# A change to a kernel

A Trainium2 kernel in raw Bass for eight cores. Each change is traced through the code before it is run; then its result is given, and at the end why.

## The inputs

From the reference program:

~~~python
D_MODEL = 1024
BATCH = 2
SEQ = 8192
DEPTH = 1
HEAD_DIM = 64
N_Q_HEADS = D_MODEL // HEAD_DIM
N_KV_HEADS = N_Q_HEADS // 8
GROUP = N_Q_HEADS // N_KV_HEADS
WINDOW = 128
BLOCK = 128
ATTN_WIDTH = N_Q_HEADS * HEAD_DIM
KV_WIDTH = N_KV_HEADS * HEAD_DIM
CONV_WIDTH = D_MODEL
CONV_K = 3
N_BRANCH = 2
D_FF = -(-8 * D_MODEL // (3 * 256)) * 256
IN_WIDTH = ATTN_WIDTH + 2 * KV_WIDTH + 3 * CONV_WIDTH + N_BRANCH * D_MODEL
N_MOD = 6
EPS = 1e-6
kernel_name = "hybrid_swa_sink_shortconv_gated_merge_adaln_block"
def setup_inputs(seed: int = 0) -> dict:
    key = jax.random.key(seed)
    ks = jax.random.split(key, 16)
    f32 = jnp.float32
    nrm = lambda k, shape, s: jax.random.normal(k, shape, f32) * s
    return {
        "x": nrm(ks[0], (BATCH, SEQ, D_MODEL), 1.0),
        "c": nrm(ks[1], (BATCH, D_MODEL), 1.0),
        "w_ada": nrm(ks[2], (DEPTH, D_MODEL, N_MOD * D_MODEL), D_MODEL ** -0.5),
        "b_ada": nrm(ks[3], (DEPTH, N_MOD * D_MODEL), 0.02),
        "g_mix": 1.0 + nrm(ks[4], (DEPTH, D_MODEL), 0.02),
        "w_in": nrm(ks[5], (DEPTH, D_MODEL, IN_WIDTH), D_MODEL ** -0.5),
        "b_in": nrm(ks[6], (DEPTH, IN_WIDTH), 0.02),
        "sinks": nrm(ks[7], (DEPTH, N_Q_HEADS), 0.5),
        "conv_w": nrm(ks[8], (DEPTH, CONV_K, CONV_WIDTH), CONV_K ** -0.5),
        "w_out": nrm(ks[9], (DEPTH, D_MODEL, D_MODEL), D_MODEL ** -0.5),
        "g_ffn": 1.0 + nrm(ks[10], (DEPTH, D_MODEL), 0.02),
        "w_ffn_in": nrm(ks[11], (DEPTH, D_MODEL, 2 * D_FF), D_MODEL ** -0.5),
        "w_ffn_out": nrm(ks[12], (DEPTH, D_FF, D_MODEL), D_FF ** -0.5),
        "g_final": 1.0 + nrm(ks[13], (D_MODEL,), 0.02),
    }
~~~

## The kernel

This version passes the check below. Parts that the changes do not touch are left out, as marked.

~~~python
import contextlib
import numpy as np
import concourse.bass as bass
import concourse.mybir as mybir
from concourse.bass_utils import run_bass_kernel_spmd
F32 = mybir.dt.float32
BF16 = mybir.dt.bfloat16
AF = mybir.ActivationFunctionType
ALU = mybir.AluOpType
AX = mybir.AxisListType
D = 1024
NT = 2048
NTH = NT + 128
DFF = 2816
NFC = 22
FGROUPS = [list(range(0, 8)), list(range(8, 15)), list(range(15, 22))]
NZ = 50
EPS = 1e-6
NCORES = 8
CW = 410
NCST = 163
class Op:
    __slots__ = ("eng", "fns", "deps", "cost", "prio", "dma", "nbytes", "idx", "sem", "value", "need",
                 "start", "end", "clock", "left", "users", "lat")
class Prog:
    ENGS = ("pe", "act", "dve", "pool", "sp")
    WINDOW = 0.25
    def __init__(self):
        self.ops = []
        self.segs = {}
        self.prio = 0.0
        self.sem_prev = {}
    def _touch(self, space, lo, hi):
        segs = self.segs.setdefault(space, [])
        out = []
        i = 0
        n = len(segs)
        a, b = 0, n
        while a < b:
            m = (a + b) // 2
            if segs[m][1] <= lo:
                a = m + 1
            else:
                b = m
        i = a
        pos = lo
        new = []
        j = i
        while j < n and segs[j][0] < hi:
            s = segs[j]
            if s[0] > pos:
                g = [pos, s[0], None, []]
                new.append(g)
                out.append(g)
                pos = s[0]
            if s[0] < pos:
                new.append([s[0], pos, s[2], list(s[3])])
                s = [pos, s[1], s[2], s[3]]
            if s[1] > hi:
                mid = [s[0], hi, s[2], list(s[3])]
                new.append(mid)
                out.append(mid)
                new.append([hi, s[1], s[2], s[3]])
                pos = hi
            else:
                new.append(s)
                out.append(s)
                pos = s[1]
            j += 1
        if pos < hi:
            g = [pos, hi, None, []]
            new.append(g)
            out.append(g)
        segs[i:j] = new
        return out
    def op(self, eng, fns, reads=(), writes=(), cost=0.3, dma=None, nbytes=0, prio=None, after=(), lat=0.0):
        o = Op()
        o.eng, o.cost, o.dma, o.nbytes, o.lat = eng, cost, dma, nbytes, lat
        o.fns = fns if isinstance(fns, list) else [fns]
        o.idx = len(self.ops)
        o.prio = self.prio if prio is None else prio
        o.deps = {}
        o.need = False
        for iv in reads:
            for s in self._touch(*iv):
                if s[2] is not None:
                    o.deps[s[2].idx] = "raw"
                s[3].append(o)
        for iv in writes:
            for s in self._touch(*iv):
                if s[2] is not None:
                    o.deps.setdefault(s[2].idx, "waw")
                for rd in s[3]:
                    if rd is not o:
                        o.deps.setdefault(rd.idx, "war")
                s[2] = o
                s[3] = []
        for p in after:
            o.deps.setdefault(p.idx, "raw")
        if dma is not None:
            if dma in self.sem_prev:
                o.deps[self.sem_prev[dma].idx] = "raw"
            self.sem_prev[dma] = o
        o.deps.pop(o.idx, None)
        self.ops.append(o)
        return o
    def schedule(self):
        ops = self.ops
        for o in ops:
            o.users = []
        for o in ops:
            o.left = len(o.deps)
            for d in o.deps:
                ops[d].users.append(o)
# ... lines 115 to 123 left out
        while done < len(ops):
# ... lines 125 to 151 left out
            else:
                o.end = free[e]
            done += 1
            for u in o.users:
                kind = u.deps[o.idx]
                if u.eng == e and o.dma is None:
                    r = o.end if (e == "pe" or kind == "war") else o.end + 0.06
                else:
                    r = o.end + (0.25 if e == "pe" else 0.12)
                u.value = None
                if u.left == len(u.deps):
                    u.start = 0.0
                u.start = max(u.start, r)
                u.left -= 1
                if u.left == 0:
                    ready[u.eng].append(u)
        self.order = order
        return order
    def link(self):
        ops = self.ops
        for o in ops:
            for d, kind in o.deps.items():
                p = ops[d]
                if p.dma is None and o.dma is None and p.eng == o.eng and (p.eng == "pe" or kind == "war"):
                    continue
                p.need = True
# ... lines 178 to 193 left out
        total = len(ops)
# ... lines 195 to 225 left out
        self.waits = waits
    def replay(self, eng, engine, sems):
        for o in self.order[eng]:
            for s, v in self.waits[o.idx].items():
                engine.wait_ge(sems[s], v)
            ins = None
            for fn in o.fns:
                ins = fn(engine)
            if o.dma is not None:
                ins.then_inc(sems[o.dma], 16)
            elif o.need:
                ins.then_inc(sems[eng], 1)
class Buf:
    def __init__(self, nc, name, offset, n, dt):
        self.t = nc.alloc_sbuf_tensor_at(name, [128, n], dt, offset=offset)
        self.at, self.n = offset, n
        self.es = 4 if dt == F32 else 2
    def __getitem__(self, ab):
        a, b = ab
        return self.t[:, a:b]
    def iv(self, a=0, b=None):
        b = self.n if b is None else b
        return ("s", self.at + a * self.es, self.at + b * self.es)
def act_us(n, ptr=1):
    return 0.17 + 0.09 * ptr + n * 0.000833
def dve_us(n, rate=1.0, psum=False):
    return (0.21 if psum else 0.17) + n * 0.00104 / rate
def pool_us(n):
    return 0.15 + n * 0.0023
MM = 0.2158
def build_program():
    nc = bass.Bass("TRN2", target_bir_lowering=False)
    P = Prog()
    def din(name, shape):
        return nc.dram_tensor(name, list(shape), F32, kind="ExternalInput").ap()
    xt_d = din("xt", [4, 128, 4096])
# ... lines 262 to 270 left out
    mscr_d = nc.dram_tensor("mscr", [4, 4, 1024], F32, kind="Internal").ap()
    out_d = nc.dram_tensor("out", [4, 128, 4096], F32, kind="ExternalOutput").ap()
    base = 16512
    A_X = base
    A_H = A_X + 65536
    A_MG = A_H + 34816
    A_K = A_MG + 32768
    A_V = A_K + 4352
    A_WS = A_V + 4352
    A_AT = A_WS + 16384
    A_C = A_AT + 48384
    def buf(name, at, n, dt):
        return Buf(nc, name, at, n, dt)
    X = buf("xres", A_X, 16384, F32)
    H = buf("h", A_H, 8 * NTH, BF16)
    MG = buf("mg", A_MG, 16384, BF16)
    KT = buf("kT", A_K, NTH, BF16)
    VS = buf("vS", A_V, NTH, BF16)
    WS = buf("ws", A_WS, 8192, BF16)
    QT = buf("qT", A_AT, 2048, BF16)
    U = buf("u", A_AT + 4096, 2052, F32)
    CV = buf("cv", A_AT + 12320, 2048, F32)
    TA = buf("ta", A_AT + 20512, 2048, F32)
    CX = buf("cx", A_AT + 28704, 820, F32)
    TG = buf("tg", A_AT + 32000, 1024, F32)
    RD = buf("rden", A_AT + 36096, 512, F32)
    NR = buf("nrm", A_AT + 38144, 768, F32)
    PT = buf("pT", A_AT + 41216, 3072, BF16)
    VT = buf("vT", A_AT + 47360, 512, BF16)
    XH = buf("xh", A_AT, 1024, F32)
    XN0 = buf("xn0", A_AT + 12320, 4096, BF16)
    XNH = buf("xnH", A_AT + 20512, 1024, BF16)
    XN = buf("xn", A_MG + 4096, 4096, BF16)
    WA = [buf("wadaA", A_MG, 8192, BF16), buf("wadaB", A_MG + 16384, 8192, BF16)]
    MROW = buf("mrow", A_MG + 12288, 1024, F32)
    FS = buf("fws", A_AT + 12320, 8192, BF16)
    SQ = buf("sq", A_AT + 28704, 1536, F32)
    ACC = buf("acc", A_AT, 1024, F32)
    RS = buf("rs", A_AT + 4096, 2048, F32)
    SG = buf("sg", A_AT + 41216, 1536, BF16)
    FO = buf("fwo", A_WS, 8192, BF16)
    F2 = buf("fws2", A_K, 4096, BF16)
    F3 = buf("fws3", A_AT + 34848, 2048, BF16)
    at = A_C
    places = {}
    for name, n, dt in (("cst", NCST, F32), ("mask", 896, BF16), ("onesf", 128, F32), ("onesb", 64, BF16),
                        ("scf", 8, F32), ("scb", 8, BF16), ("screp", 256, BF16), ("esink", 8, F32), ("hb", NZ, F32),
                        ("modc", 48, F32), ("a1", 8, F32), ("a2", 8, F32), ("ga1", 8, F32), ("eps", 1, F32),
# ... lines 319 to 322 left out
    CST, MASK, ONESF, ONESB = places["cst"], places["mask"], places["onesf"], places["onesb"]
    SCF, SCB, SCREP, ESINK, HB = places["scf"], places["scb"], places["screp"], places["esink"], places["hb"]
    MODC, A1, A2, GA1, EPSC, MC4 = places["modc"], places["a1"], places["a2"], places["ga1"], places["eps"], places["mc4"]
    SS, RSTD, IDENT = places["ss"], places["rstd"], places["ident"]
    O_C, O_BADA, O_GMIX, O_GFFN, O_GFIN, O_BIN, O_SINK, O_CONV, O_FLAG = 0, 8, 56, 64, 72, 80, 130, 138, 162
    def cst(o, n=1):
        return CST[o, o + n]
    cst_iv = CST.iv()
    es = contextlib.ExitStack()
    with es:
        psum = es.enter_context(nc.psum_tensor("psum", [128, 4096], F32))
        def bank(b, n=1):
            return psum[:, b * 512:(b + n) * 512]
        def pv_(b, n=1):
            return ("p", b, b + n)
        banks = [0, 1, 2, 3]
        rot = [0]
        def nb():
            rot[0] += 1
            return banks[rot[0] % len(banks)]
        def h_iv(col, n):
            return [H.iv(k * NTH + col, k * NTH + col + n) for k in range(8)]
        def hk(k, col, n):
            return H[k * NTH + col, k * NTH + col + n]
        h3 = H.t[:].rearrange("p (k t) -> p k t", k=8)
        P.prio = 0
        P.op("sp", lambda e: e.dma_start(out=CST.t[:], in_=cst_d), writes=[cst_iv], dma="d_cst", cost=0.1, nbytes=83000)
        P.op("pool", lambda e: e.dma_start(out=IDENT.t[:], in_=msk_d[:, 896:1024]), writes=[IDENT.iv()], dma="d_id", cost=0.6, nbytes=65536)
        def load_x(tt, src, after=()):
            last = None
            for q in range(2):
                a = tt * 4096 + q * 2048
                last = P.op("sp", lambda e, a=a, q=q: e.dma_start(out=X[a, a + 2048], in_=src[tt, :, q * 2048:(q + 1) * 2048]),
                     writes=[X.iv(a, a + 2048)], dma=f"d_x{tt}{q}", cost=0.1, nbytes=1048576, after=after)
            return last
        load_x(0, xtok_d)
        P.op("sp", lambda e: e.dma_start(out=XH.t[:], in_=xhalo_d), writes=[XH.iv()], dma="d_xh", cost=0.1, nbytes=524288)
        def load_wada(v, st, parts=4, after=()):
            w = 8192 // parts
            out = []
            for q in range(parts):
                out.append(P.op("pool", lambda e, q=q: e.dma_start(out=st[q * w, (q + 1) * w], in_=wada_d[v, :, q * w:(q + 1) * w]),
                                writes=[st.iv(q * w, (q + 1) * w)], dma=f"d_wa{st.at}_{q}", cost=0.7, nbytes=4194304 // parts, after=after))
            return out
        load_wada(1, WA[0])
        wa_parts = load_wada(0, WA[1])
        zsrc = {}
        for zi in range(NZ):
            zsrc[zi] = (win_d, zi)
        for co in range(8):
            zsrc[NZ + co] = (wout_d, co)
        zloaded = set()
        def load_z(zi, after=()):
            if zi in zloaded or zi not in zsrc:
                return
# ... lines 378 to 390 left out
        load_x(3, xtok_d, after=(x2,))
        P.op("dve", lambda e: e.memset(EPSC.t[:], EPS), writes=[EPSC.iv()], cost=0.1)
        P.op("dve", lambda e: e.memset(ONESF.t[:], 1.0), writes=[ONESF.iv()], cost=0.2)
        P.op("dve", lambda e: e.memset(ONESB.t[:], 1.0), writes=[ONESB.iv()], cost=0.2)
        P.op("act", lambda e: e.activation(out=SCF.t[:], in_=cst(O_C, 8), func=AF.Silu), reads=[cst_iv], writes=[SCF.iv()], cost=1.5)
        P.op("dve", lambda e: e.tensor_copy(out=SCB.t[:], in_=SCF.t[:]), reads=[SCF.iv()], writes=[SCB.iv()], cost=0.17)
        P.op("dve", lambda e: e.tensor_copy(out=SCREP.t[:].rearrange("p (k n) -> p k n", k=8),
                                            in_=SCF.t[:].rearrange("p (k o) -> p k o", o=1).to_broadcast([128, 8, 32])),
             reads=[SCF.iv()], writes=[SCREP.iv()], cost=0.5)
        P.op("dve", lambda e: e.tensor_scalar(out=HB.t[:], in0=cst(O_BIN, NZ), scalar1=0.5, scalar2=None, op0=ALU.mult),
             reads=[cst_iv], writes=[HB.iv()], cost=0.2)
        P.op("act", lambda e: e.activation(out=ESINK.t[:], in_=cst(O_SINK, 8), func=AF.Exp), reads=[cst_iv], writes=[ESINK.iv()], cost=1.5)
        def rstd_of(total, n, sd):
            b = nb()
            P.op("pe", [lambda e: e.matmul(bank(b)[:, 0:n], lhsT=ONESF.t[:], rhs=total[0][total[1], total[1] + n], start=True, stop=True)],
                 reads=[ONESF.iv(), total[0].iv(total[1], total[1] + n)], writes=[pv_(b)], cost=4 * n / 2400 + 0.2)
            d, o = sd
            P.op("act", lambda e: e.activation(out=d[o, o + n], in_=bank(b)[:, 0:n], func=AF.Sqrt, bias=EPSC.t[:], scale=1.0 / D),
                 reads=[pv_(b), EPSC.iv()], writes=[d.iv(o, o + n)], cost=act_us(n))
            P.op("dve", lambda e: e.reciprocal(out=d[o + n, o + 2 * n], in_=d[o, o + n]),
                 reads=[d.iv(o, o + n)], writes=[d.iv(o + n, o + 2 * n)], cost=0.1 + n * 0.0066)
        def scaled(src, a, n, rs, hcol, eng):
            d, o = rs
            P.op(eng, lambda e: e.tensor_tensor(out=h3[:, :, hcol:hcol + n], in0=src[a, a + 8 * n].rearrange("p (k t) -> p k t", k=8),
                                                in1=d[o, o + n].rearrange("p (o t) -> p o t", o=1).to_broadcast([128, 8, n]), op=ALU.mult),
                 reads=[src.iv(a, a + 8 * n), d.iv(o, o + n)], writes=h_iv(hcol, n),
                 cost=dve_us(8 * n) if eng == "dve" else pool_us(8 * n))
        def affine(hcol, n, acol, shcol, ivs):
            for k in range(8):
                P.op("dve", lambda e, k=k: e.tensor_scalar(out=hk(k, hcol, n), in0=hk(k, hcol, n), scalar1=acol[:, k:k + 1],
                                                           scalar2=shcol[:, k:k + 1], op0=ALU.mult, op1=ALU.add),
                     reads=ivs + [H.iv(k * NTH + hcol, k * NTH + hcol + n)], writes=[H.iv(k * NTH + hcol, k * NTH + hcol + n)],
                     cost=dve_us(n, 4))
        def stats(src, a, nblk, s0, out):
            for i in range(nblk):
                P.op("act", lambda e, i=i: e.activation(out=out[i * 1024, (i + 1) * 1024], in_=src[a + i * 1024, a + (i + 1) * 1024],
                                                        func=AF.Square, accum_out=SS[s0 + i, s0 + i + 1]),
                     reads=[src.iv(a + i * 1024, a + (i + 1) * 1024)], writes=[out.iv(i * 1024, (i + 1) * 1024), SS.iv(s0 + i, s0 + i + 1)],
                     cost=1.24)
        def roots(s0, n):
            P.op("act", lambda e: e.activation(out=RSTD[s0, s0 + n], in_=SS[s0, s0 + n], func=AF.Sqrt, bias=EPSC.t[:], scale=1.0 / D),
                 reads=[SS.iv(s0, s0 + n), EPSC.iv()], writes=[RSTD.iv(s0, s0 + n)], cost=1.6)
            P.op("dve", lambda e: e.reciprocal(out=RSTD[s0, s0 + n], in_=RSTD[s0, s0 + n]),
                 reads=[RSTD.iv(s0, s0 + n)], writes=[RSTD.iv(s0, s0 + n)], cost=0.16)
        def scale(src, a, nblk, s0, out, engs):
            for i in range(nblk):
                io = dict(reads=[src.iv(a + i * 1024, a + (i + 1) * 1024), RSTD.iv(s0 + i, s0 + i + 1)],
                          writes=[out.iv(i * 1024, (i + 1) * 1024)])
                if engs[i] == "act":
                    P.op("act", lambda e, i=i: e.activation(out=out[i * 1024, (i + 1) * 1024], in_=src[a + i * 1024, a + (i + 1) * 1024],
                                                            func=AF.Copy, scale=RSTD[s0 + i, s0 + i + 1]), cost=1.15, **io)
                else:
                    P.op("dve", lambda e, i=i: e.tensor_scalar(out=out[i * 1024, (i + 1) * 1024], in0=src[a + i * 1024, a + (i + 1) * 1024],
                                                               scalar1=RSTD[s0 + i, s0 + i + 1], scalar2=None, op0=ALU.mult), cost=0.75, **io)
        def turn(xn, nblk, hcol, bks, engs):
            n = nblk * 128
            per = 1024 // n
            for g in range(8 // per):
                b = bks[g] if bks else nb()
                tp = bank(b).bitcast(BF16)
                P.op("pe", [lambda e, j=j, i=i, g=g, tp=tp: e.transpose(tp[:, j * n + i * 128:j * n + (i + 1) * 128],
                                                                 xn[i * 1024 + (g * per + j) * 128, i * 1024 + (g * per + j + 1) * 128],
                                                                 IDENT.t[:]) for j in range(per) for i in range(nblk)],
                     reads=[xn.iv(), IDENT.iv()], writes=[pv_(b)], cost=0.105 * per * nblk)
                for j in range(per):
                    k = g * per + j
                    io = dict(reads=[pv_(b), A1.iv(), MODC.iv(0, 8)], writes=[H.iv(k * NTH + hcol, k * NTH + hcol + n)])
                    src = tp[:, j * n:(j + 1) * n]
                    if engs[g % len(engs)] == "act":
                        P.op("act", lambda e, k=k, src=src: e.activation(out=hk(k, hcol, n), in_=src, func=AF.Identity,
                                                                         bias=MODC[k, k + 1], scale=A1[k, k + 1]), cost=act_us(n), **io)
                    else:
                        P.op("dve", lambda e, k=k, src=src: e.tensor_scalar(out=hk(k, hcol, n), in0=src, scalar1=A1[k, k + 1],
                                                                            scalar2=MODC[k, k + 1], op0=ALU.mult, op1=ALU.add),
                             cost=dve_us(n, 1, True), **io)
        def prep(tt):
            stats(X, tt * 4096, 4, 1 + 4 * tt, XN)
            roots(1 + 4 * tt, 4)
            scale(X, tt * 4096, 4, 1 + 4 * tt, XN, ("act", "dve", "act", "dve"))
        def turned(tt):
            turn(XN, 4, 128 + 512 * tt, None, ("dve",))
        stats(X, 0, 4, 1, XN0)
        stats(XH, 0, 1, 0, XNH)
        roots(0, 5)
        scale(X, 0, 4, 1, XN0, ("dve", "act", "dve", "dve"))
        scale(XH, 0, 1, 0, XNH, ("act",))
        def mods_cols(v, st, half):
            b = nb()
            for k in range(8):
                P.op("pe", [lambda e, k=k, j=j: e.matmul(bank(b)[:, j:j + 1], lhsT=st[k * 1024 + j * 128, k * 1024 + (j + 1) * 128],
                                                         rhs=SCB[k, k + 1], start=(k == 0 and j == 0), stop=(k == 7 and j == 7),
                                                         skip_group_check=True) for j in range(8)],
                     reads=[st.iv(k * 1024, (k + 1) * 1024), SCB.iv()], writes=[pv_(b)], cost=0.8)
            P.op("dve", lambda e: e.tensor_tensor(out=MODC[v * 8, v * 8 + 8], in0=bank(b)[:, 0:8], in1=cst(O_BADA + 8 * v, 8), op=ALU.add),
                 reads=[pv_(b), cst_iv], writes=[MODC.iv(v * 8, v * 8 + 8)], cost=0.2)
        mods_cols(1, WA[0], 0)
        P.op("dve", lambda e: e.scalar_tensor_tensor(out=A1.t[:], in0=MODC[8, 16], scalar=1.0, in1=cst(O_GMIX, 8), op0=ALU.add, op1=ALU.mult),
             reads=[MODC.iv(8, 16), cst_iv], writes=[A1.iv()], cost=0.2)
        mods_cols(0, WA[1], 0)
        turn(XN0, 4, 128, (4, 5, 6, 7), ("dve", "act"))
        turn(XNH, 1, 0, None, ("act", "dve"))
        uses = {zi: 4 for zi in range(NZ + 8)}
        for zi in [0, 1] + [2 + 6 * c + which for c in range(8) for which in (2, 3)]:
            uses[zi] = 5
        def used(zi):
            uses[zi] -= 1
            if uses[zi] == 0:
                load_z(zi + 8)
        def group(zi, col, n):
# ... lines 500 to 505 left out
            return b
        def bias(zi):
            return cst(O_BIN + zi)
        def k_tile(col, n):
# ... lines 510 to 524 left out
        def k_v(tt):
            k_tile(128 + 512 * tt, 512)
            v_tile(128 + 512 * tt, 512)
        def ZB(c, which):
            return 2 + 6 * c + which
        Q_, GA_, CX_, CC_, CB_, GC_ = range(6)
        marks = []
# ... lines 532 to 592 left out
        def kbs(s):
            return [kb for kb in (2 * s - 1, 2 * s) if kb <= 15]
# ... lines 595 to 620 left out
        def pv(c, s, o):
            def part(kb, bk, c0, w, p0, start):
                out = []
                for den in (0, 256):
# ... lines 625 to 631 left out
            def ivs(kb):
                return [VS.iv((kb + 1) * 128, (kb + 2) * 128), ONESB.iv(), PT.iv(o, o + 1024)]
# ... lines 634 to 658 left out
        def merge(c, i):
            a = 256 * i
            no = (i % 3) * 256
            m0 = c * 2048 + a
            P.op("pool", lambda e: e.tensor_tensor(out=MG[m0, m0 + 256], in0=NR[no, no + 256], in1=CV[a, a + 256], op=ALU.add),
                 reads=[NR.iv(no, no + 256), CV.iv(a, a + 256)], writes=[MG.iv(m0, m0 + 256)], cost=pool_us(256))
        def mods_rows(slot, v):
            load_wada(v, WA[1], 2, after=(marks[-1],))
            for hf in range(2):
                b = nb()
                P.op("pe", [lambda e, i=i, q=q, b=b, hf=hf: e.matmul(bank(b)[32 * q:32 * q + 32, :], lhsT=SCREP[(4 * i + q) * 32, (4 * i + q + 1) * 32],
                                                         rhs=WA[1][(4 * i + q) * 1024 + hf * 512, (4 * i + q) * 1024 + hf * 512 + 512],
                                                         start=(i == 0), stop=(i == 1), skip_group_check=True, tile_position=(0, 32 * q))
                            for i in range(2) for q in range(4)],
                     reads=[WA[1].iv(), SCREP.iv()], writes=[pv_(b)], cost=0.8)
                P.op("act", lambda e, hf=hf, b=b: e.activation(out=MROW[hf * 512, hf * 512 + 512], in_=bank(b), func=AF.Copy),
                     reads=[pv_(b)], writes=[MROW.iv(hf * 512, hf * 512 + 512)], cost=act_us(512, 0))
            dv = ("d", slot, slot + 1)
            P.op("sp", lambda e: e.dma_start(out=mscr_d[slot], in_=MROW.t[0:128:32, :]), reads=[MROW.iv()], writes=[dv],
                 dma="d_mr", cost=0.1, nbytes=16384)
            mo = slot * 32
            P.op("sp", lambda e: e.dma_start(out=MC4[mo, mo + 32].rearrange("p (q j) -> p q j", q=4),
                                             in_=mscr_d[slot].rearrange("q (j p) -> p q j", p=128),
                                             allow_slow_non_contiguous=True),
                 reads=[dv], writes=[MC4.iv(mo, mo + 32)], dma="d_mc", cost=0.1, nbytes=600000)
            P.op("dve", lambda e: e.tensor_reduce(out=MODC[v * 8, v * 8 + 8], in_=MC4[mo, mo + 32].rearrange("p (q j) -> p j q", q=4),
                                                  axis=AX.X, op=ALU.add),
                 reads=[MC4.iv(mo, mo + 32)], writes=[MODC.iv(v * 8, v * 8 + 8)], cost=0.2)
            P.op("dve", lambda e: e.tensor_tensor(out=MODC[v * 8, v * 8 + 8], in0=MODC[v * 8, v * 8 + 8], in1=cst(O_BADA + 8 * v, 8), op=ALU.add),
                 reads=[MODC.iv(v * 8, v * 8 + 8), cst_iv], writes=[MODC.iv(v * 8, v * 8 + 8)], cost=0.2)
            if v == 4:
                P.op("dve", lambda e: e.scalar_tensor_tensor(out=A2.t[:], in0=MODC[32, 40], scalar=1.0, in1=cst(O_GFFN, 8),
                                                             op0=ALU.add, op1=ALU.mult),
                     reads=[MODC.iv(32, 40), cst_iv], writes=[A2.iv()], cost=0.2)
            if v == 2:
                P.op("dve", lambda e: e.tensor_scalar(out=GA1.t[:], in0=MODC[16, 24], scalar1=0.5, scalar2=None, op0=ALU.mult),
                     reads=[MODC.iv(16, 24)], writes=[GA1.iv()], cost=0.2)
        pos = [100.0]
        def step_pos(n=1):
            pos[0] += n
            P.prio = pos[0]
# ... lines 700 to 708 left out
        def attn(c, s):
            o = scores(c, s)
            pv(c, s, o)
        for c in range(8):
            conv_done.clear()
            if c == 0:
# ... lines 715 to 718 left out
                for t in range(4):
# ... lines 720 to 727 left out
                    if t > 0:
                        seq += conv[max(2, cut[t - 1]):cut[t]]
                seq += conv[cut[3]:cut[4]]
            else:
                seq = [lambda t=t: q_tile(c, t) for t in range(4)] + [lambda t=t: ga_tile(c, t) for t in range(4)] + conv_seq(c, False)
            n = len(seq)
            first = n - 18
            steps = 0
            for i, f in enumerate(seq):
                step_pos()
                f()
                if c == 3 and i < 4:
                    load_x(i, xt_d, after=(marks[-1],))
                if c in (1, 2) and i == 2:
                    mods_rows(2 * (c - 1), (3, 4, 2, 5)[2 * (c - 1)])
                if c in (1, 2) and i == 14:
                    mods_rows(2 * (c - 1) + 1, (3, 4, 2, 5)[2 * (c - 1) + 1])
                if i >= first and steps < 9 and (i - first) % 2 == 1:
                    attn(c, steps)
                    steps += 1
            while steps < 9:
                attn(c, steps)
                steps += 1
            assert not pending
        def xi(tt, co, lo=0, n=512):
            a = (tt * 8 + co) * 512 + lo
            return a, a + n
        sqn = [0]
        def square_add(tt, co, lo, n, acc, addeng):
            a0, a1 = xi(tt, co, lo, n)
            if co == 0:
                P.op("act", lambda e: e.activation(out=ACC[acc, acc + n], in_=X[a0, a1], func=AF.Square),
                     reads=[X.iv(a0, a1)], writes=[ACC.iv(acc, acc + n)], cost=act_us(n, 0))
                return
            o = (sqn[0] % 3) * 512
            sqn[0] += 1
            P.op("act", lambda e: e.activation(out=SQ[o, o + n], in_=X[a0, a1], func=AF.Square),
                 reads=[X.iv(a0, a1)], writes=[SQ.iv(o, o + n)], cost=act_us(n, 0))
            P.op(addeng, lambda e: e.tensor_tensor(out=ACC[acc, acc + n], in0=ACC[acc, acc + n], in1=SQ[o, o + n], op=ALU.add),
                 reads=[ACC.iv(acc, acc + n), SQ.iv(o, o + n)], writes=[ACC.iv(acc, acc + n)],
                 cost=pool_us(n) if addeng == "pool" else dve_us(n))
        def w_out(tt, co):
            zi = NZ + co
            s = zi % 8
            b = nb()
            P.op("pe", [lambda e, c=c: e.matmul(bank(b), lhsT=WS[s * 1024 + c * 128, s * 1024 + (c + 1) * 128],
                                                rhs=MG[c * 2048 + tt * 512, c * 2048 + (tt + 1) * 512], start=(c == 0), stop=(c == 7))
                        for c in range(8)],
                 reads=[WS.iv(s * 1024, (s + 1) * 1024)] + [MG.iv(c * 2048 + tt * 512, c * 2048 + (tt + 1) * 512) for c in range(8)],
                 writes=[pv_(b)], cost=8 * MM)
            a0, a1 = xi(tt, co)
            P.op("dve", lambda e: e.scalar_tensor_tensor(out=X[a0, a1], in0=bank(b), scalar=GA1[co, co + 1], in1=X[a0, a1],
                                                         op0=ALU.mult, op1=ALU.add),
                 reads=[pv_(b), GA1.iv(), X.iv(a0, a1)], writes=[X.iv(a0, a1)], cost=dve_us(512, 1, True))
            square_add(tt, co, 0, 512, (tt % 2) * 512, "pool")
        def second_norm(tt):
            ro = (tt % 2) * 1024
            rstd_of((ACC, (tt % 2) * 512), 512, (RS, ro))
            P.prio = pos[0] + 9
            for k in range(8):
                a = tt * 4096 + k * 512
                P.op("dve", lambda e, a=a, k=k: e.tensor_tensor(out=hk(k, 128 + 512 * tt, 512), in0=X[a, a + 512], in1=RS[ro + 512, ro + 1024], op=ALU.mult),
                     reads=[X.iv(a, a + 512), RS.iv(ro + 512, ro + 1024)], writes=[H.iv(k * NTH + 128 + 512 * tt, k * NTH + 640 + 512 * tt)],
                     cost=dve_us(512))
            affine(128 + 512 * tt, 512, A2.t, MODC[24, 32], [A2.iv(), MODC.iv(24, 32)])
        floaded = set()
        sgn = [0]
        def fslot(zi):
            if zi < LASTZ + 8:
                return FS, zi % 8 * 1024
            i = zi - LASTZ - 8
            return (F2, i * 1024) if i < 4 else (F3, (i - 4) * 1024)
        LASTZ = 2 * FGROUPS[2][0]
        def load_f(zi):
            if zi in floaded or zi >= 2 * NFC:
                return
            floaded.add(zi)
            w, o = fslot(zi)
            P.op("pool", lambda e: e.dma_start(out=w[o, o + 1024], in_=wfi_d[zi]),
                 writes=[w.iv(o, o + 1024)], dma=f"d_f{w.at}_{o}", cost=0.6, nbytes=524288)
        def load_fo(jl, j):
            P.op("pool", lambda e: e.dma_start(out=FO[jl * 1024, (jl + 1) * 1024], in_=wfo_d[j]),
                 writes=[FO.iv(jl * 1024, (jl + 1) * 1024)], dma=f"d_fo{jl}", cost=0.6, nbytes=524288)
        def ff_in(j, jl, tt):
            bs = []
            for z in (2 * j, 2 * j + 1):
                w, wo = fslot(z)
                b = nb()
                bs.append(b)
                P.op("pe", [lambda e, k=k, w=w, wo=wo, b=b: e.matmul(bank(b), lhsT=w[wo + k * 128, wo + (k + 1) * 128],
                                                                     rhs=hk(k, 128 + tt * 512, 512), start=(k == 0), stop=(k == 7)) for k in range(8)],
                     reads=[w.iv(wo, wo + 1024)] + h_iv(128 + tt * 512, 512), writes=[pv_(b)], cost=8 * MM)
            o = (sgn[0] % 3) * 512
            sgn[0] += 1
            P.op("act", lambda e: e.activation(out=SG[o, o + 512], in_=bank(bs[0]), func=AF.Silu),
                 reads=[pv_(bs[0])], writes=[SG.iv(o, o + 512)], cost=act_us(512, 0))
            m0 = jl * 2048 + tt * 512
            P.op("dve", lambda e: e.tensor_tensor(out=MG[m0, m0 + 512], in0=bank(bs[1]), in1=SG[o, o + 512], op=ALU.mult),
                 reads=[pv_(bs[1]), SG.iv(o, o + 512)], writes=[MG.iv(m0, m0 + 512)], cost=dve_us(512, 1, True))
        def ff_out(nj, tt, co, lo, n):
            b = nb()
            P.op("pe", [lambda e, jl=jl: e.matmul(bank(b)[:, 0:n], lhsT=FO[jl * 1024 + co * 128, jl * 1024 + (co + 1) * 128],
                                                  rhs=MG[jl * 2048 + tt * 512 + lo, jl * 2048 + tt * 512 + lo + n],
                                                  start=(jl == 0), stop=(jl == nj - 1)) for jl in range(nj)],
                 reads=[FO.iv(jl * 1024 + co * 128, jl * 1024 + (co + 1) * 128) for jl in range(nj)]
                 + [MG.iv(jl * 2048 + tt * 512 + lo, jl * 2048 + tt * 512 + lo + n) for jl in range(nj)],
                 writes=[pv_(b)], cost=nj * max(n / 2400 + 0.0025, 0.1))
            a0, a1 = xi(tt, co, lo, n)
            P.op("dve", lambda e: e.scalar_tensor_tensor(out=X[a0, a1], in0=bank(b)[:, 0:n], scalar=MODC[40 + co, 41 + co], in1=X[a0, a1],
                                                         op0=ALU.mult, op1=ALU.add),
                 reads=[pv_(b), MODC.iv(40, 48), X.iv(a0, a1)], writes=[X.iv(a0, a1)], cost=dve_us(n, 1, True))
        outs = []
        def finish_tile(tt, lo, n, i):
            ro = (i % 2) * 1024
            rstd_of((ACC, (i % 2) * 512), n, (RS, ro))
            for co in range(8):
                a0, a1 = xi(tt, co, lo, n)
                P.op("dve", lambda e, co=co, a0=a0, a1=a1: e.scalar_tensor_tensor(
                        out=X[a0, a1], in0=X[a0, a1], scalar=cst(O_GFIN + co), in1=RS[ro + n, ro + 2 * n], op0=ALU.mult, op1=ALU.mult),
                     reads=[X.iv(a0, a1), RS.iv(ro + n, ro + 2 * n), cst_iv], writes=[X.iv(a0, a1)], cost=dve_us(n))
                if co % 2 == 1:
                    s = f"d_o{co // 2}"
                    src = X[tt * 4096 + (co - 1) * 512, tt * 4096 + (co + 1) * 512].rearrange("p (k t) -> p k t", k=2)[:, :, lo:lo + n]
                    dst = out_d[tt, :, (co - 1) * 512:(co + 1) * 512].rearrange("p (k t) -> p k t", k=2)[:, :, lo:lo + n]
                    P.op("sp", lambda e, src=src, dst=dst: e.dma_start(out=dst, in_=src),
                         reads=[X.iv(*xi(tt, co - 1, lo, n)), X.iv(*xi(tt, co, lo, n))], writes=[("o", tt * 100 + co * 10 + lo // 256, tt * 100 + co * 10 + lo // 256 + 1)],
                         dma=s, cost=0.1, nbytes=n * 1024)
        banks[:] = [4, 5, 6, 7, 0, 1, 2, 3]
        rot[0] = -1
        for z in range(6):
            load_f(z)
        for what, tt in (("w", 0), ("w", 1), ("w", 2), ("f", 0), ("w", 3), ("f", 1), ("f", 2), ("f", 3)):
            if what == "w":
                for co in range(8):
                    step_pos()
                    w_out(tt, co)
                second_norm(tt)
            else:
                for j in range(3):
                    step_pos(2)
                    ff_in(j, j, tt)
        for G, js in enumerate(FGROUPS):
            last = G == len(FGROUPS) - 1
            nj = len(js)
            if last:
                for j in js:
                    load_f(2 * j)
                    load_f(2 * j + 1)
            else:
                for j in js[3 if G == 0 else 0:]:
                    load_f(2 * j)
                    load_f(2 * j + 1)
                    for tt in range(4):
                        step_pos(2)
                        ff_in(j, js.index(j), tt)
            for jl, j in enumerate(js):
                load_fo(jl, j)
            tiles = [(tt, 0, 512) for tt in range(4)] if not last else [(0, 0, 512), (1, 0, 512), (2, 0, 512), (3, 0, 256), (3, 256, 256)]
            for i, (tt, lo, n) in enumerate(tiles):
                if last and lo == 0:
                    for jl, j in enumerate(js):
                        step_pos(2)
                        ff_in(j, jl, tt)
                for co in range(8):
                    step_pos()
                    ff_out(nj, tt, co, lo, n)
                    if last:
                        square_add(tt, co, lo, n, (i % 2) * 512, "pool" if i < len(tiles) - 1 else "dve")
                if last:
                    P.prio = pos[0] + (6 if i < len(tiles) - 2 else 3)
                    finish_tile(tt, lo, n, i)
        P.schedule()
        P.link()
        sems = {}
        for s in list(Prog.ENGS) + sorted(P.dma_cnt):
            sems[s] = es.enter_context(nc.semaphore("s_" + s))
        block = es.enter_context(nc.Block())
        @block.tensor
        def _(eng):
            P.replay("pe", eng, sems)
        @block.scalar
        def _(eng):
            P.replay("act", eng, sems)
        @block.vector
        def _(eng):
            P.replay("dve", eng, sems)
        @block.gpsimd
        def _(eng):
            P.replay("pool", eng, sems)
        @block.sync
        def _(eng):
            P.replay("sp", eng, sems)
            for i in range(4):
                eng.wait_ge(sems[f"d_o{i}"], P.dma_cnt[f"d_o{i}"])
    return nc, P
def _col(vec, nchunks):
    return np.asarray(vec, np.float32).reshape(nchunks, 128).T
def prepare_inputs(x, c, w_ada, b_ada, g_mix, w_in, b_in, sinks, conv_w, w_out, g_ffn, w_ffn_in, w_ffn_out, g_final):
    f32 = np.float32
# ... lines 927 to 976 left out
        cst = np.concatenate([_col(c[b], 8), _col(b_ada, 48), _col(g_mix, 8), _col(g_ffn, 8), _col(g_final, 8), b_in[cols].T,
                              sink_col, convw_col, flag], axis=1)
        msk = np.concatenate([cur, prev, cur, prev, zero if first else prev, cur, prev, eye], axis=1)
        in_maps.append(dict(xt=xt, xtok=xtok, xhalo=xhalo, cst=np.ascontiguousarray(cst.astype(f32)), msk=np.ascontiguousarray(msk),
                            w_ada_l=w_ada_l, w_in_l=w_in_l, w_out_l=w_out_l, w_fi_l=w_fi_l, w_fo_l=w_fo_l))
    return in_maps
_CACHE = {}
# ... lines 984 to 995 left out
~~~

## The check

Each version is built for the chip and then run in the instruction-level simulator with its race detector on. The run must end, and the outputs must be finite and agree with the reference within bounds. A version can fail by a data race, a semaphore race, a deadlock, NaN or inf, wrong values, a read of memory that it has not written, or a refusal by the build. The simulator fills memory that was never written with NaN and refuses most reads of bytes that still belong to an earlier tile.

## Change 1, to the kernel above

~~~diff
--- before.py
+++ after.py
@@ -30,6 +30,7 @@
         self.segs = {}
         self.prio = 0.0
         self.sem_prev = {}
+        self.last = {}
     def _touch(self, space, lo, hi):
         segs = self.segs.setdefault(space, [])
         out = []
@@ -102,6 +103,7 @@
                 o.deps[self.sem_prev[dma].idx] = "raw"
             self.sem_prev[dma] = o
         o.deps.pop(o.idx, None)
+        self.last[eng] = o
         self.ops.append(o)
         return o
     def schedule(self):
@@ -161,7 +163,7 @@
                 u.value = None
                 if u.left == len(u.deps):
                     u.start = 0.0
-                u.start = max(u.start, r)
+                u.start = max(u.start, r + u.lat)
                 u.left -= 1
                 if u.left == 0:
                     ready[u.eng].append(u)
@@ -302,7 +304,7 @@
     XNH = buf("xnH", A_AT + 20512, 1024, BF16)
     XN = buf("xn", A_MG + 4096, 4096, BF16)
     WA = [buf("wadaA", A_MG, 8192, BF16), buf("wadaB", A_MG + 16384, 8192, BF16)]
-    MROW = buf("mrow", A_MG + 12288, 1024, F32)
+    MROW = buf("mrow", A_X, 1024, F32)
     FS = buf("fws", A_AT + 12320, 8192, BF16)
     SQ = buf("sq", A_AT + 28704, 1536, F32)
     ACC = buf("acc", A_AT, 1024, F32)
@@ -348,19 +350,19 @@
         P.prio = 0
         P.op("sp", lambda e: e.dma_start(out=CST.t[:], in_=cst_d), writes=[cst_iv], dma="d_cst", cost=0.1, nbytes=83000)
         P.op("pool", lambda e: e.dma_start(out=IDENT.t[:], in_=msk_d[:, 896:1024]), writes=[IDENT.iv()], dma="d_id", cost=0.6, nbytes=65536)
-        def load_x(tt, src, after=()):
+        def load_x(tt, src, after=(), only=None):
             last = None
-            for q in range(2):
+            for q in range(2) if only is None else (only,):
                 a = tt * 4096 + q * 2048
                 last = P.op("sp", lambda e, a=a, q=q: e.dma_start(out=X[a, a + 2048], in_=src[tt, :, q * 2048:(q + 1) * 2048]),
                      writes=[X.iv(a, a + 2048)], dma=f"d_x{tt}{q}", cost=0.1, nbytes=1048576, after=after)
             return last
         load_x(0, xtok_d)
         P.op("sp", lambda e: e.dma_start(out=XH.t[:], in_=xhalo_d), writes=[XH.iv()], dma="d_xh", cost=0.1, nbytes=524288)
-        def load_wada(v, st, parts=4, after=()):
+        def load_wada(v, st, parts=4, after=(), only=None):
             w = 8192 // parts
             out = []
-            for q in range(parts):
+            for q in range(parts) if only is None else (only,):
                 out.append(P.op("pool", lambda e, q=q: e.dma_start(out=st[q * w, (q + 1) * w], in_=wada_d[v, :, q * w:(q + 1) * w]),
                                 writes=[st.iv(q * w, (q + 1) * w)], dma=f"d_wa{st.at}_{q}", cost=0.7, nbytes=4194304 // parts, after=after))
             return out
@@ -400,10 +402,10 @@
         P.op("dve", lambda e: e.tensor_scalar(out=HB.t[:], in0=cst(O_BIN, NZ), scalar1=0.5, scalar2=None, op0=ALU.mult),
              reads=[cst_iv], writes=[HB.iv()], cost=0.2)
         P.op("act", lambda e: e.activation(out=ESINK.t[:], in_=cst(O_SINK, 8), func=AF.Exp), reads=[cst_iv], writes=[ESINK.iv()], cost=1.5)
-        def rstd_of(total, n, sd):
+        def rstd_of(total, n, sd, slack=1.5):
             b = nb()
             P.op("pe", [lambda e: e.matmul(bank(b)[:, 0:n], lhsT=ONESF.t[:], rhs=total[0][total[1], total[1] + n], start=True, stop=True)],
-                 reads=[ONESF.iv(), total[0].iv(total[1], total[1] + n)], writes=[pv_(b)], cost=4 * n / 2400 + 0.2)
+                 reads=[ONESF.iv(), total[0].iv(total[1], total[1] + n)], writes=[pv_(b)], cost=4 * n / 2400 + 0.2, lat=slack)
             d, o = sd
             P.op("act", lambda e: e.activation(out=d[o, o + n], in_=bank(b)[:, 0:n], func=AF.Sqrt, bias=EPSC.t[:], scale=1.0 / D),
                  reads=[pv_(b), EPSC.iv()], writes=[d.iv(o, o + n)], cost=act_us(n))
@@ -421,8 +423,15 @@
                                                            scalar2=shcol[:, k:k + 1], op0=ALU.mult, op1=ALU.add),
                      reads=ivs + [H.iv(k * NTH + hcol, k * NTH + hcol + n)], writes=[H.iv(k * NTH + hcol, k * NTH + hcol + n)],
                      cost=dve_us(n, 4))
-        def stats(src, a, nblk, s0, out):
+        def stats(src, a, nblk, s0, out, engs=("act",)):
             for i in range(nblk):
+                if engs[i % len(engs)] == "dve":
+                    P.op("dve", lambda e, i=i: e.scalar_tensor_tensor(out=out[i * 1024, (i + 1) * 1024], in0=src[a + i * 1024, a + (i + 1) * 1024],
+                                                                      scalar=1.0, in1=src[a + i * 1024, a + (i + 1) * 1024], op0=ALU.mult,
+                                                                      op1=ALU.mult, accum_out=SS[s0 + i, s0 + i + 1]),
+                         reads=[src.iv(a + i * 1024, a + (i + 1) * 1024)],
+                         writes=[out.iv(i * 1024, (i + 1) * 1024), SS.iv(s0 + i, s0 + i + 1)], cost=1.3)
+                    continue
                 P.op("act", lambda e, i=i: e.activation(out=out[i * 1024, (i + 1) * 1024], in_=src[a + i * 1024, a + (i + 1) * 1024],
                                                         func=AF.Square, accum_out=SS[s0 + i, s0 + i + 1]),
                      reads=[src.iv(a + i * 1024, a + (i + 1) * 1024)], writes=[out.iv(i * 1024, (i + 1) * 1024), SS.iv(s0 + i, s0 + i + 1)],
@@ -462,11 +471,11 @@
                     else:
                         P.op("dve", lambda e, k=k, src=src: e.tensor_scalar(out=hk(k, hcol, n), in0=src, scalar1=A1[k, k + 1],
                                                                             scalar2=MODC[k, k + 1], op0=ALU.mult, op1=ALU.add),
-                             cost=dve_us(n, 1, True), **io)
+                             cost=0.1 + n * 0.00073, **io)
         def prep(tt):
-            stats(X, tt * 4096, 4, 1 + 4 * tt, XN)
+            stats(X, tt * 4096, 4, 1 + 4 * tt, XN, ("act", "dve") if tt == 1 else ("act", "act", "act", "dve"))
             roots(1 + 4 * tt, 4)
-            scale(X, tt * 4096, 4, 1 + 4 * tt, XN, ("act", "dve", "act", "dve"))
+            scale(X, tt * 4096, 4, 1 + 4 * tt, XN, ("dve",) * 4 if tt == 1 else ("dve", "act", "dve", "dve"))
         def turned(tt):
             turn(XN, 4, 128 + 512 * tt, None, ("dve",))
         stats(X, 0, 4, 1, XN0)
@@ -488,7 +497,7 @@
              reads=[MODC.iv(8, 16), cst_iv], writes=[A1.iv()], cost=0.2)
         mods_cols(0, WA[1], 0)
         turn(XN0, 4, 128, (4, 5, 6, 7), ("dve", "act"))
-        turn(XNH, 1, 0, None, ("act", "dve"))
+        turn(XNH, 1, 0, None, ("dve",))
         uses = {zi: 4 for zi in range(NZ + 8)}
         for zi in [0, 1] + [2 + 6 * c + which for c in range(8) for which in (2, 3)]:
             uses[zi] = 5
@@ -663,7 +672,6 @@
             P.op("pool", lambda e: e.tensor_tensor(out=MG[m0, m0 + 256], in0=NR[no, no + 256], in1=CV[a, a + 256], op=ALU.add),
                  reads=[NR.iv(no, no + 256), CV.iv(a, a + 256)], writes=[MG.iv(m0, m0 + 256)], cost=pool_us(256))
         def mods_rows(slot, v):
-            load_wada(v, WA[1], 2, after=(marks[-1],))
             for hf in range(2):
                 b = nb()
                 P.op("pe", [lambda e, i=i, q=q, b=b, hf=hf: e.matmul(bank(b)[32 * q:32 * q + 32, :], lhsT=SCREP[(4 * i + q) * 32, (4 * i + q + 1) * 32],
@@ -736,12 +744,15 @@
             for i, f in enumerate(seq):
                 step_pos()
                 f()
-                if c == 3 and i < 4:
-                    load_x(i, xt_d, after=(marks[-1],))
-                if c in (1, 2) and i == 2:
-                    mods_rows(2 * (c - 1), (3, 4, 2, 5)[2 * (c - 1)])
-                if c in (1, 2) and i == 14:
-                    mods_rows(2 * (c - 1) + 1, (3, 4, 2, 5)[2 * (c - 1) + 1])
+                at = (c - 1) * n + i
+                if c in (1, 2, 3):
+                    m, r = divmod(at - 1, 19)
+                    if 0 <= m < 4 and r % 3 == 0 and r < 12:
+                        load_wada((3, 4, 2, 5)[m], WA[1], 4, after=(P.last["act"],), only=r // 3)
+                    if 0 <= m < 4 and r == 15:
+                        mods_rows(m, (3, 4, 2, 5)[m])
+                if c in (4, 5) and i % 6 == 2 and i < 24:
+                    load_x((c - 4) * 2 + i // 12, xt_d, after=(P.last["act"],), only=i // 6 % 2)
                 if i >= first and steps < 9 and (i - first) % 2 == 1:
                     attn(c, steps)
                     steps += 1
@@ -789,7 +800,11 @@
                 P.op("dve", lambda e, a=a, k=k: e.tensor_tensor(out=hk(k, 128 + 512 * tt, 512), in0=X[a, a + 512], in1=RS[ro + 512, ro + 1024], op=ALU.mult),
                      reads=[X.iv(a, a + 512), RS.iv(ro + 512, ro + 1024)], writes=[H.iv(k * NTH + 128 + 512 * tt, k * NTH + 640 + 512 * tt)],
                      cost=dve_us(512))
-            affine(128 + 512 * tt, 512, A2.t, MODC[24, 32], [A2.iv(), MODC.iv(24, 32)])
+            for k in range(8):
+                iv = H.iv(k * NTH + 128 + 512 * tt, k * NTH + 640 + 512 * tt)
+                P.op("act", lambda e, k=k: e.activation(out=hk(k, 128 + 512 * tt, 512), in_=hk(k, 128 + 512 * tt, 512), func=AF.Identity,
+                                                        bias=MODC[24 + k, 25 + k], scale=A2[k, k + 1]),
+                     reads=[iv, A2.iv(), MODC.iv(24, 32)], writes=[iv], cost=act_us(512))
         floaded = set()
         sgn = [0]
         def fslot(zi):
@@ -837,16 +852,25 @@
                                                          op0=ALU.mult, op1=ALU.add),
                  reads=[pv_(b), MODC.iv(40, 48), X.iv(a0, a1)], writes=[X.iv(a0, a1)], cost=dve_us(n, 1, True))
         outs = []
-        def finish_tile(tt, lo, n, i):
+        def finish_tile(tt, lo, n, i, on_dve=()):
             ro = (i % 2) * 1024
-            rstd_of((ACC, (i % 2) * 512), n, (RS, ro))
+            P.prio = pos[0] + (5 if n == 512 else 0)
+            rstd_of((ACC, (i % 2) * 512), n, (RS, ro), 1.5 if n == 512 else 0.0)
+            P.prio = pos[0] + (14 if n == 512 else 1)
             for co in range(8):
                 a0, a1 = xi(tt, co, lo, n)
-                P.op("dve", lambda e, co=co, a0=a0, a1=a1: e.scalar_tensor_tensor(
-                        out=X[a0, a1], in0=X[a0, a1], scalar=cst(O_GFIN + co), in1=RS[ro + n, ro + 2 * n], op0=ALU.mult, op1=ALU.mult),
-                     reads=[X.iv(a0, a1), RS.iv(ro + n, ro + 2 * n), cst_iv], writes=[X.iv(a0, a1)], cost=dve_us(n))
+                rs = RS[ro + n, ro + 2 * n]
+                io = dict(reads=[X.iv(a0, a1), RS.iv(ro + n, ro + 2 * n), cst_iv], writes=[X.iv(a0, a1)])
+                if n == 512 or co in on_dve:
+                    P.op("dve", lambda e, co=co, a0=a0, a1=a1: e.scalar_tensor_tensor(
+                            out=X[a0, a1], in0=X[a0, a1], scalar=cst(O_GFIN + co), in1=rs, op0=ALU.mult, op1=ALU.mult), cost=dve_us(n), **io)
+                else:
+                    P.op("act", lambda e, co=co, a0=a0, a1=a1: e.activation(out=X[a0, a1], in_=X[a0, a1], func=AF.Copy, scale=cst(O_GFIN + co)),
+                         reads=[X.iv(a0, a1), cst_iv], writes=[X.iv(a0, a1)], cost=act_us(n), prio=P.prio - 8)
+                    P.op("pool", lambda e, a0=a0, a1=a1: e.tensor_tensor(out=X[a0, a1], in0=X[a0, a1], in1=rs, op=ALU.mult),
+                         cost=pool_us(n), **io)
                 if co % 2 == 1:
-                    s = f"d_o{co // 2}"
+                    s = f"d_o{co // 2 + (4 if lo else 0)}"
                     src = X[tt * 4096 + (co - 1) * 512, tt * 4096 + (co + 1) * 512].rearrange("p (k t) -> p k t", k=2)[:, :, lo:lo + n]
                     dst = out_d[tt, :, (co - 1) * 512:(co + 1) * 512].rearrange("p (k t) -> p k t", k=2)[:, :, lo:lo + n]
                     P.op("sp", lambda e, src=src, dst=dst: e.dma_start(out=dst, in_=src),
@@ -854,7 +878,7 @@
                          dma=s, cost=0.1, nbytes=n * 1024)
         banks[:] = [4, 5, 6, 7, 0, 1, 2, 3]
         rot[0] = -1
-        for z in range(6):
+        for z in range(8):
             load_f(z)
         for what, tt in (("w", 0), ("w", 1), ("w", 2), ("f", 0), ("w", 3), ("f", 1), ("f", 2), ("f", 3)):
             if what == "w":
@@ -863,7 +887,7 @@
                     w_out(tt, co)
                 second_norm(tt)
             else:
-                for j in range(3):
+                for j in range(4):
                     step_pos(2)
                     ff_in(j, j, tt)
         for G, js in enumerate(FGROUPS):
@@ -874,7 +898,7 @@
                     load_f(2 * j)
                     load_f(2 * j + 1)
             else:
-                for j in js[3 if G == 0 else 0:]:
+                for j in js[4 if G == 0 else 0:]:
                     load_f(2 * j)
                     load_f(2 * j + 1)
                     for tt in range(4):
@@ -882,20 +906,32 @@
                         ff_in(j, js.index(j), tt)
             for jl, j in enumerate(js):
                 load_fo(jl, j)
-            tiles = [(tt, 0, 512) for tt in range(4)] if not last else [(0, 0, 512), (1, 0, 512), (2, 0, 512), (3, 0, 256), (3, 256, 256)]
-            for i, (tt, lo, n) in enumerate(tiles):
-                if last and lo == 0:
-                    for jl, j in enumerate(js):
-                        step_pos(2)
-                        ff_in(j, jl, tt)
-                for co in range(8):
+            def out_of(i, tt, lo, n, cos, end):
+                for co in cos:
                     step_pos()
                     ff_out(nj, tt, co, lo, n)
                     if last:
-                        square_add(tt, co, lo, n, (i % 2) * 512, "pool" if i < len(tiles) - 1 else "dve")
-                if last:
-                    P.prio = pos[0] + (6 if i < len(tiles) - 2 else 3)
+                        square_add(tt, co, lo, n, (i % 2) * 512, "pool" if not end or co in (1, 2) else "dve")
+                if last and n == 512:
                     finish_tile(tt, lo, n, i)
+            def in_of(tt, part):
+                for j in part:
+                    step_pos(2)
+                    ff_in(j, js.index(j), tt)
+            every = list(range(8))
+            if not last:
+                for tt in range(4):
+                    out_of(tt, tt, 0, 512, every, False)
+                continue
+            in_of(0, js)
+            for tt in range(1, 4):
+                in_of(tt, js[:1])
+                out_of(tt - 1, tt - 1, 0, 512, every, False)
+                in_of(tt, js[1:])
+            out_of(3, 3, 0, 256, every, False)
+            out_of(4, 3, 256, 256, every, True)
+            finish_tile(3, 0, 256, 3, (6, 7))
+            finish_tile(3, 256, 256, 4, every)
         P.schedule()
         P.link()
         sems = {}
@@ -917,7 +953,7 @@
         @block.sync
         def _(eng):
             P.replay("sp", eng, sems)
-            for i in range(4):
+            for i in range(8):
                 eng.wait_ge(sems[f"d_o{i}"], P.dma_cnt[f"d_o{i}"])
     return nc, P
 def _col(vec, nchunks):
~~~

### Trace

1. The hunks in order.
 - `Prog`: new `self.last[eng] = o`. `schedule` adds `u.lat` to modelled start times.
 - `MROW` moves from `A_MG + 12288` to `A_X`, 4096 bytes.
 - `load_x` and `load_wada` gain `only`.
 - `rstd_of` passes `lat=slack`.
 - `stats` gains a DVE form with `accum_out`. `prep` and `turn(XNH…)` change engines.
 - `mods_rows` loses its own load. Loads of `WA[1]`, the row passes and the `load_x(…, xt_d)` calls are spread over c = 1..5.
 - `second_norm`: the affine goes to ACT.
 - `finish_tile`: an ACT plus Pool form for n = 256, and semaphores `d_o4`..`d_o7`.
 - Eight early `load_f` calls, four early `ff_in` columns, and a new tail order. The SP end waits cover eight semaphores.

2. `only`. `for q in range(2) if only is None else (only,)` iterates either the range or a one-element tuple. With `only=1`, `a = tt*4096 + 2048` and the semaphore is `d_x{tt}1`, as before. For `load_wada` with 4 parts, `w = 2048`, and q = 0..3 cover 8192 elements. The names `d_wa{at}_0..3` already exist from the first load, and `sem_prev` chains each reuse to the previous DMA by a raw dependency. No two DMAs on one semaphore are in flight together.

3. Does every modulation vector still get loaded and reduced? `at = (c-1)*n + i`, `m, r = divmod(at-1, 19)`. At at = 0 this gives (-1, 18), which is excluded. For m = 0 loads come at at = 1, 4, 7, 10 and the rows at 16. For m = 1: 20, 23, 26, 29, rows at 35. For m = 2: 39 to 48, rows at 54. For m = 3: 58, 61, 64, 67, rows at 73. All four parts precede each row pass. The last needs 3n > 73, so n ≥ 25.
 `conv_seq` is left out, so n is not printed. The visible parts are four `q_tile` and four `ga_tile` entries. `uses` gives five uses each for columns 2 and 3 and four each for CB and GC, 18 more group uses. If each is one entry, n is at least 26, the range reaches 77, and at = 73 is c = 3, i = 21. If halo tiles shared an entry and nothing else were in the list, n would be 24 and v = 5 would be missing. The printed counts favour enough room; this stays a residual doubt.

4. Does the tile reload cover X? For c = 4, i = 2, 8, 14, 20 give tile `i // 12` = 0, 0, 1, 1 and half `i // 6 % 2` = 0, 1, 0, 1. For c = 5 the same gives tiles 2 and 3. All eight halves load once, if n ≥ 21. `w_out` reads X later, through `X.iv`.

5. `MROW` at `A_X` aliases X elements 0..1023, tile 0. Who else uses those bytes? `load_x(0, xtok_d)` writes them, and `stats(X,0,…)` and `scale(X,0,…)` read them at the start. Those come earlier in program order. `MROW.iv` and `X.iv` both return `("s", …)` byte intervals, so the first `MROW` write depends on those readers. The `d_mr` DMA reads `MROW.iv()`. The next row pass takes a WAR dependency on that DMA, and so does `load_x(0, …, only=0)` at c = 4. In `link`, an edge whose producer is a DMA is not skipped, since `p.dma is None` is false. All 128 rows are written, because q = 0..3 each write 32 PSUM partitions. The alias is ordered.

6. Would the old place have clashed? `A_MG + 12288` is MG chunk 3, written by `merge` at c = 3, and a row pass now falls there. The move avoids it. `WA[1]` covers bytes 16384..32767 of MG, chunks 4..7. Chunk 4 is first written at c = 4, after at = 73, and `MG.iv` overlaps `WA[1].iv`, so the write waits. `XN` covers 4096..12287, outside.

7. `after=(P.last["act"],)`. The key exists, as ACT ops precede. The edge goes to an earlier op and is kept in `deps`, so the dependency graph stays acyclic. `lat` alters modelled times, not `deps`. Parts of `schedule` are left out, but the printed line admits an op only when `u.left == 0`. No cycle arises.

8. DVE `stats`: `in0` and `in1` are the same X slice, starting at partition 0, so the warning on different quadrants does not apply. It computes x·1·x and sums into fp32 `SS`. Does `accum_out` sum when `op1` is mult? The Trainium skill does not state the reduction of this builder argument; a product would give wrong values. It is the form a square-sum would take, but is not proven here. The writes list includes both `out` and `SS`, and `roots` reads all of `SS`, so the accumulator read gets a semaphore wait, which the Trainium skill's VectorE page requires even on the same engine.

9. `scale` with four DVE entries: WAW on the same engine is not skipped (only "war" is), so it waits. `turn(XNH, 1, 0, None, ("dve",))`: n = 128, per = 8, one bank; `engs[0 % 1]` is DVE. Reading bf16 from PSUM on VectorE is permitted by the Trainium skill's PSUM page.

10. `second_norm`: ACT reads and writes `hk(k, 128 + 512*tt, 512)` with `bias=MODC[24+k, 25+k]`, `scale=A2[k, k+1]`. It depends raw on the DVE multiply through `iv`, and `ff_in` reads `h_iv`. The arithmetic is scale then bias, as in `affine`. `A2` comes from v = 4 and `MODC[24:32]` from v = 3, both in c ≤ 3.

11. Early FFN. `load_f(0..7)` fill `FS` slots 0..7, ending at `A_AT + 28704`, just at `SQ`. `ff_in` for j = 0..3 uses z = 0..7 for every tt. Then j = 4 loads z = 8, 9 into slots 0, 1 after all readers in program order. `js[4:]` matches `range(4)`: no column is skipped or done twice. MG chunk 3 columns of tt are rewritten only after `w_out(tt)` read them.

12. Tail. `in_of(0, js)`; tt = 1 runs `js[:1]`, output of tile 0, then `js[1:]`; likewise 2 and 3. Each tile's seven inputs precede its output. Tile 3 halves follow with i = 3 and i = 4. ACC: i = 3 uses 512..767, i = 4 uses 0..255, after the i = 2 matmul read 0..511. RS: i = 3 uses 1024..1535, i = 4 uses 0..511. Delaying `finish_tile(3, 0, …)` past the second half destroys neither.

13. `finish_tile` at n = 256, i = 3: co 0..5 take ACT then Pool. ACT multiplies X by gain in place after the square reads, a same-engine WAR in queue order. The Trainium skill's PSUM page says the ScalarE queue is strict FIFO. Does ACC see scaled data? The squares are traced before it, so no. Pool multiplies by `rs`, raw on both ACT and the reciprocal, all in SBUF. The DMA reads both X slices after Pool. `rs` is local to each call, so late binding is harmless.

14. `d_o`: lo = 256 uses 4..7, once each; all eight keys exist, and SP waits on all. Four more semaphores bring the visible names to about sixty, below the 256 on the core, of which some are reserved.

15. Weighing: no certain fault. The riskiest new access is `MROW` over X, closed by `return ("s", self.at + a * self.es, …)`, which orders it against X. The remaining doubts are n and the `accum_out` reduction. A pass is forecast.

Verdict before the run: it passes the check (chance of passing: 84 in 100).

### Result

The version passed the check. It also gave the right result on a Trainium2 chip.

## Why change 1 passed

A near version read memory that it had not written, or went out of bounds:

~~~text
RuntimeError: Attempt to read data for sbuf tensor mg_45 (id: 8) accessed memory that's potentially conflicting with
  - mrow_65 (line 242, 
~~~

From that version to this one:

~~~diff
--- before.py
+++ after.py
@@ -305,5 +305,5 @@
     XN = buf("xn", A_MG + 4096, 4096, BF16)
     WA = [buf("wadaA", A_MG, 8192, BF16), buf("wadaB", A_MG + 16384, 8192, BF16)]
-    MROW = buf("mrow", A_MG + 12288, 1024, F32)
+    MROW = buf("mrow", A_X, 1024, F32)
     FS = buf("fws", A_AT + 12320, 8192, BF16)
     SQ = buf("sq", A_AT + 28704, 1536, F32)
~~~

Spreading the row passes is what puts `MROW` at risk. `MG` chunk c holds 2048 bf16 elements, 4096 bytes, so the old `A_MG + 12288` is exactly chunk 3. Before, all row passes came at c = 1 and 2, ahead of the c = 3 merges. Now the fourth comes at `at = 73`. With n = 26, the trace's count, that is c = 3, i = 21, among the `attn(3, …)` steps, the first of which follows i = 9. The exact merge calls are left out.

The near version keeps the old address, and its message reports a read of `mg` conflicting with `mrow`. The likely reader is a `w_out` matmul finding chunk-3 bytes that `MROW` took over after a merge wrote them; the message does not name the instruction. The interval tracking orders the writers but cannot bring back overwritten data.

`MROW = buf("mrow", A_X, 1024, F32)` puts the row over tile 0 of X, whose first contents have been consumed. Since `iv` gives byte ranges in one space "s", `load_x(0, xt_d, …, only=0)` at c = 4 waits for the `d_mr` read and then refills those bytes. The rule comes from the code: a scratch alias must fall where the owner's data is dead.

The trace in hindsight. One detail is false and harmless: step 8 says `roots` reads all of `SS`, while it reads `SS.iv(s0, s0 + n)`, which still covers the columns that its `stats` call wrote. Step 6 decided it: it placed `A_MG + 12288` on chunk 3 with a row pass falling at c = 3 (step 3 had put the last one there, at i = 21), which is the near version's conflict, and step 5 closed the new address by byte intervals and the later reload. The pass settles for this kernel the two open doubts: in step 3, whether n reaches 25 so that v = 5 is reduced, which rested on the left-out `conv_seq`; and in step 8, whether the DVE `accum_out` sums the squares. Step 6 also relied on the chunk-3 merges being traced during c = 3, which the left-out calls decide; step 13's order of squares before scaling is printed.

To carry over. When a change moves a scratch buffer's use later in the program, list each buffer sharing its bytes and check whether that buffer's data is still to be read at the new time; tracked dependencies order an overwrite but do not preserve the data.
